# A change to a kernel

A Trainium2 kernel in Tile. Each change is traced through the code before it is run; then its result is given, and at the end why.

## The inputs

From the reference program:

~~~python
D_MODEL = 1024
BATCH = 1
SEQ = 2048
DEPTH = 1
N_MIXERS = 2
EPS = 1e-6
ATT_Q_HEADS = 16
ATT_KV_HEADS = 4
ATT_GROUP = ATT_Q_HEADS // ATT_KV_HEADS
ATT_HEAD_DIM = 64
WINDOW = 128
ATT_BLOCK = 128
REL_BUCKETS = 32
REL_MAX_DIST = 128
RET_HEADS = 4
RET_QK_DIM = D_MODEL // RET_HEADS
RET_V_DIM = 2 * RET_QK_DIM
RET_CHUNK = 128
ROPE_BASE = 10000.0
FFN_HIDDEN = -(-8 * D_MODEL // (3 * 256)) * 256
kernel_name = 'hybrid_swa_sink_retention_encoder'
_drawn_inputs = setup_inputs
def setup_inputs(seed: int = 0) -> dict:
    key = jax.random.key(seed)
    ks = jax.random.split(key, 20)
    D = D_MODEL
    n_att = (DEPTH + N_MIXERS - 1) // N_MIXERS
    n_ret = DEPTH // N_MIXERS
    f32 = jnp.float32
    def w(k, shape, fan_in, scale=1.0):
        return jax.random.normal(k, shape, f32) * (scale * fan_in ** -0.5)
    att_qkv_w = (ATT_Q_HEADS + 2 * ATT_KV_HEADS) * ATT_HEAD_DIM
    ret_in_w = 2 * RET_HEADS * RET_QK_DIM + 2 * RET_HEADS * RET_V_DIM
    gam = 1.0 - np.exp(np.linspace(math.log(1 / 32), math.log(1 / 512), RET_HEADS))
    base_logit = jnp.asarray(np.log(gam / (1.0 - gam)), f32)
    return {
        'x': jax.random.normal(ks[0], (BATCH, SEQ, D), f32),
        'c': jax.random.normal(ks[1], (BATCH, D), f32),
        'rel_bias': jax.random.normal(ks[2], (REL_BUCKETS, ATT_Q_HEADS), f32) * 0.5,
        'att_w_qkv': w(ks[3], (n_att, D, att_qkv_w), D),
        'att_w_o': w(ks[4], (n_att, ATT_Q_HEADS * ATT_HEAD_DIM, D), ATT_Q_HEADS * ATT_HEAD_DIM),
        'att_sink': jax.random.normal(ks[5], (n_att, ATT_Q_HEADS), f32),
        'ret_w_in': w(ks[6], (n_ret, D, ret_in_w), D),
        'ret_w_o': w(ks[7], (n_ret, RET_HEADS * RET_V_DIM, D), RET_HEADS * RET_V_DIM),
        'ret_decay_fwd': base_logit[None] + 0.1 * jax.random.normal(ks[8], (n_ret, RET_HEADS), f32),
        'ret_decay_bwd': base_logit[None] + 0.1 * jax.random.normal(ks[9], (n_ret, RET_HEADS), f32),
        'ada_w': w(ks[10], (DEPTH, D, 6 * D), D, 0.5),
        'ada_b': 0.02 * jax.random.normal(ks[11], (DEPTH, 6 * D), f32),
        'mix_norm_pre': 1.0 + 0.05 * jax.random.normal(ks[12], (DEPTH, D), f32),
        'mix_norm_post': 1.0 + 0.05 * jax.random.normal(ks[13], (DEPTH, D), f32),
        'ffn_norm_pre': 1.0 + 0.05 * jax.random.normal(ks[14], (DEPTH, D), f32),
        'ffn_norm_post': 1.0 + 0.05 * jax.random.normal(ks[15], (DEPTH, D), f32),
        'ffn_w_in': w(ks[16], (DEPTH, D, 2 * FFN_HIDDEN), D),
        'ffn_w_out': w(ks[17], (DEPTH, FFN_HIDDEN, D), FFN_HIDDEN),
    }
def setup_inputs(seed=0):
    import zlib
    import numpy as np
    out = dict(_drawn_inputs(seed))
    spreads = {}
    factors = {'att_sink': 8.0,
     'mix_norm_pre': 4.959,
     'mix_norm_post': 3.444,
     'ffn_norm_pre': 3.089,
     'ffn_norm_post': 4.093}
    for name, (base, spread) in spreads.items():
        noise = np.random.default_rng([zlib.crc32(name.encode()), seed]).standard_normal(out[name].shape)
        drawn = base * np.exp(spread * noise) if base else spread * noise
        out[name] = __import__('jax').numpy.asarray(drawn.astype(out[name].dtype))
    for name, factor in factors.items():
        out[name] = (out[name] * factor).astype(out[name].dtype)
    return out
~~~

## The kernel

This version passes the check below.

~~~python
from contextlib import ExitStack
import numpy as np
import concourse.bass as bass
import concourse.tile as tile
from concourse import mybir
from concourse._compat import with_exitstack
from concourse.masks import make_identity
F32 = mybir.dt.float32
F32R = mybir.dt.float32r
AF = mybir.ActivationFunctionType
ALU = mybir.AluOpType
PSUM = bass.MemoryType.PSUM
DRAM = bass.MemoryType.DRAM
P = 128
S = 2048
D = 1024
KT = D // P
CH = 512
NCH = S // CH
NB = S // P
JB = CH // P
HEADS = 16
KVH = 4
GRP = 4
DH = 64
WIN = 128
QKV_N = (HEADS + 2 * KVH) * DH
NQ = QKV_N // P
HID = 2816
HT = HID // P
PARTS = [3, 3, 3, 3, 3, 3, 2, 2]
HALF = 1024
CPH = HALF // CH
EPS = 1e-6
RLEN = 4 * P - 1
NBUCK = 32
NORD = [8, 9, 0, 1, 2, 3, 4, 10, 11, 5, 6, 7]
WAVE = 7
C1 = WAVE * P
C2 = QKV_N - C1
MM = 0.216
LAG = 2
FILL = 4.0
HOLD = 2
def f(ap):
    return ap.bitcast(F32)
def row(ap, n):
    return bass.AP(tensor=ap.tensor, offset=ap.offset, ap=[[0, P], [1, n]])
@with_exitstack
def encoder_layer(ctx, tc, a):
    nc = tc.nc
    out = a["out"]
    act, dve, pool, pe, sp = nc.scalar, nc.vector, nc.gpsimd, nc.tensor, nc.sync
    def open_pool(stack, name, bufs=1, side="left", space=None):
        kw = {"space": space} if space is not None else {"side": side}
        return stack.enter_context(tc.tile_pool(name=name, bufs=bufs, reuse_waits="tile", **kw) if space is not DRAM
                                   else tc.tile_pool(name=name, bufs=bufs, space=DRAM))
    const = open_pool(ctx, "const")
    dram = open_pool(ctx, "dram", space=DRAM)
    q_d = [[dram.tile([P, GRP, CH], F32, name=f"q_d{c}_{g}") for g in range(KVH)] for c in range(NCH)]
    k_d = [[dram.tile([P, 2, CH], F32, name=f"k_d{c}_{g}") for g in range(KVH)] for c in range(NCH)]
    v_d = [[dram.tile([P, JB, P], F32, name=f"v_d{c}_{g}") for g in range(KVH)] for c in range(NCH)]
    o_d = [[dram.tile([P, 2, 2, CH], F32, name=f"o_d{c}_{g}") for g in range(KVH)] for c in range(NCH)]
    x1_d = [dram.tile([P, KT, CH], F32, name=f"x1_d{c}") for c in range(NCH)]
    r2_d = [dram.tile([P, CH], F32, name=f"r2_d{c}") for c in range(NCH)]
    tab_d = dram.tile([HEADS, P, RLEN], F32, name="tab_d")
    mod = const.tile([P, 48], F32, name="mod")
    adab = const.tile([P, 48], F32, name="adab")
    gains = const.tile([P, 4, KT], F32, name="gains")
    nsink = const.tile([P, HEADS], F32, name="nsink")
    ones = const.tile([P, P], F32R, name="ones")
    ident = const.tile([P, P], F32, name="ident")
    epsc = const.tile([P, 1], F32, name="epsc")
    coef = const.tile([P, 4, KT], F32, name="coef")
    dve.memset(f(ones), 1.0 / D)
    dve.memset(epsc, EPS)
    make_identity(nc, ident)
    def rstd_of(pl, psp, ptag, acc, tag):
        hi = pl.tile([P, CH], F32R, tag="nhi", name=f"nhi{tag}")
        lo = pl.tile([P, CH], F32R, tag="nlo", name=f"nlo{tag}")
        dve.tensor_copy(hi, acc)
        dve.tensor_tensor(lo, acc, f(hi), ALU.subtract)
        ps = psp.tile([P, CH], F32, tag=ptag, name=f"nst{tag}")
        pe.matmul(ps, ones, hi, start=True, stop=False)
        pe.matmul(ps, ones, lo, start=False, stop=True)
        r = pl.tile([P, CH], F32, tag="nr", name=f"nr{tag}")
        t = pl.tile([P, CH], F32, tag="nsq", name=f"nt{tag}", bufs=2)
        act.activation(r, ps, AF.Ln, bias=epsc)
        act.activation(r, r, AF.Exp, scale=-0.5)
        act.activation(t, r, AF.Square)
        dve.scalar_tensor_tensor(t, ps, EPS, t, ALU.add, ALU.mult)
        dve.tensor_scalar(t, t, -0.5, 1.5, ALU.mult, ALU.add)
        dve.tensor_tensor(r, r, t, ALU.mult)
        return r
    def three(ps, w, h, first=False, last=False):
        pe.matmul(ps, w[0], h[0], start=first, stop=False)
        pe.matmul(ps, w[0], h[1], start=False, stop=False)
        pe.matmul(ps, w[1], h[0], start=False, stop=last)
    def split(hi, lo, src, eng):
        act.copy(hi, src)
        eng.tensor_tensor(lo, src, f(hi), ALU.subtract)
    com = ExitStack()
    xs = open_pool(com, "xs", 8)
    nrm = open_pool(com, "nrm")
    ev = open_pool(com, "ev", 2)
    hs = open_pool(com, "hs", 12)
    class Chunk:
        def __init__(self, c):
            self.c, self.hh = c, [None] * KT
            self.xt = [xs.tile([P, CH], F32, tag="x", name=f"x{c}_{k}") for k in range(KT)]
            for k in range(KT):
                sp.dma_start(self.xt[k], a["xT"][c, :, k, :])
        def squares(self, engs=(pool, dve)):
            c = self.c
            acc = nrm.tile([P, CH], F32, tag="nacc", name=f"nacc{c}")
            for k in range(KT):
                if k == 0:
                    act.activation(acc, self.xt[k], AF.Square)
                else:
                    sq = nrm.tile([P, CH], F32, tag="nsq", name=f"nsq{c}_{k}", bufs=2)
                    act.activation(sq, self.xt[k], AF.Square)
                    engs[k % 2].tensor_tensor(acc, acc, sq, ALU.add)
            self.acc = acc
        def norm(self, psp, ptag):
            self.r = rstd_of(nrm, psp, ptag, self.acc, f"a{self.c}")
        def h(self, k):
            xt, c = self.xt[k], self.c
            dve.tensor_tensor(xt, xt, self.r, ALU.mult)
            act.activation(xt, xt, AF.Identity, bias=mod[:, k:k + 1], scale=coef[:, 0, k:k + 1])
            hi = hs.tile([P, CH], F32R, tag="hi", name=f"hi{c}_{k}")
            lo = hs.tile([P, CH], F32R, tag="lo", name=f"lo{c}_{k}")
            split(hi, lo, xt, dve)
            self.hh[k] = (hi, lo)
    def evac(c, n, ps, psp, ptag):
        t = ev.tile([P, 2, CH], F32R, tag="e", name=f"e{c}_{n}")
        if n < KT:
            act.activation(t[:, 0], ps, AF.Copy, scale=DH ** -0.5)
            dve.scalar_tensor_tensor(t[:, 1], ps, DH ** -0.5, f(t[:, 0]), ALU.mult, ALU.subtract)
            for j in range(2):
                h = 2 * n + j
                dst = q_d[c][h // GRP].rearrange("(i d) h t -> d i h t", i=2)[:, :, h % GRP, :]
                sp.dma_start(dst, f(t[j * DH:(j + 1) * DH]))
        elif n < KT + 2:
            split(t[:, 0], t[:, 1], ps, dve)
            for j in range(2):
                for d in range(2):
                    sp.dma_start(k_d[c][2 * (n - KT) + j][d * DH:(d + 1) * DH], f(t[j * DH:(j + 1) * DH]))
        else:
            vt = ev.tile([P, CH], F32, tag="vt", name=f"vt{c}_{n}", bufs=1)
            act.copy(vt, ps)
            pv = psp.tile([P, CH], F32, tag=ptag, name=f"pvt{c}_{n}")
            for j in range(JB):
                pe.transpose(pv[:, j * P:(j + 1) * P], vt[:, j * P:(j + 1) * P], ident)
            t = t.rearrange("p a b -> p (a b)").rearrange("p (g j i d) -> p g j i d", g=2, j=JB, i=2)
            s = pv.rearrange("p (j g d) -> p g j d", j=JB, g=2)
            for g in range(2):
                act.copy(t[:, g, :, 0, :], s[:, g])
                dve.tensor_tensor(t[:, g, :, 1, :], s[:, g], f(t[:, g, :, 0, :]), ALU.subtract)
                sp.dma_start(v_d[c][2 * (n - KT - 2) + g], f(t[:, g].rearrange("p j i d -> p j (i d)")))
    with ExitStack() as pa:
        w1 = open_pool(pa, "w1", side="right")
        w2 = open_pool(pa, "w2", side="right")
        raws = open_pool(pa, "raws", 4, side="right")
        psA = open_pool(pa, "psA", 8, space=PSUM)
        ch0 = Chunk(0)
        cb = nrm.tile([P, D], F32, name="cb")
        sp.dma_start(cb, row(a["c"], D))
        sp.dma_start(adab, a["ada_b"])
        sp.dma_start(gains, a["gains"])
        act.activation(cb, cb, AF.Silu)
        tc.keep_in_program_order(act.preload_act_table_set("natural_log_exp_and_others"))
        def ada_tile(t, pl):
            w = pl.tile([P, D], F32, tag="raw", name=f"ada{t}")
            sp.dma_start(w, a["ada_w"][t])
            dve.tensor_tensor_reduce(w, w, cb, 1.0, adab[:, t:t + 1], ALU.mult, ALU.add, mod[:, t:t + 1])
        wres = {}
        def w_piece(k, i):
            pl, lo_c, n = ((w1, 0, C1), (w2, C1, C2))[i]
            w = raws.tile([P, D], F32, tag="raw", name=f"wqkv{k}_{i}")
            sp.dma_start(w[:, :n], a["w_qkv"][k, :, lo_c:lo_c + n])
            t = pl.tile([P, 2, n], F32R, name=f"w{i}_{k}")
            split(t[:, 0], t[:, 1], w[:, :n], pool)
            for j in range(n // P):
                wres[k, NORD[lo_c // P + j]] = (t[:, 0, j * P:(j + 1) * P], t[:, 1, j * P:(j + 1) * P])
            return t
        ch0.squares((dve, dve))
        ch0.norm(psA, "mm")
        pss = {n: psA.tile([P, CH], F32, tag="mm", name=f"psq0_{n}") for n in NORD[:WAVE]}
        pieces = {}
        for k in range(KT):
            ada_tile(8 + k, raws)
            ada_tile(k, raws)
            dve.scalar_tensor_tensor(coef[:, 0, k:k + 1], mod[:, 8 + k:9 + k], 1.0, gains[:, 0, k:k + 1],
                                     ALU.add, ALU.mult)
            pieces[k, 0] = w_piece(k, 0)
            ch0.h(k)
            for n in NORD[:WAVE]:
                three(pss[n], wres[k, n], ch0.hh[k], k == 0, k == KT - 1)
        for n in NORD[:WAVE]:
            evac(0, n, pss[n], psA, "mm")
        for k in range(KT):
            pieces[k, 1] = w_piece(k, 1)
        ch1 = Chunk(1)
        ch1.squares()
        def qkv_tile(ch, n):
            ps = psA.tile([P, CH], F32, tag="mm", name=f"psq{ch.c}_{n}")
            for k in range(KT):
                three(ps, wres[k, n], ch.hh[k], k == 0, k == KT - 1)
            evac(ch.c, n, ps, psA, "mm")
        for i, n in enumerate(NORD[WAVE:]):
            qkv_tile(ch0, n)
            if i == 1:
                ch1.norm(psA, "mm")
            if i >= 1:
                ch1.h(2 * i - 2)
                ch1.h(2 * i - 1)
        for i, n in enumerate(NORD):
            qkv_tile(ch1, n)
            if i == 0:
                ch2 = Chunk(2)
                ch2.squares()
            if i == 5:
                ch2.norm(psA, "mm")
            if 7 <= i < 11:
                ch2.h(2 * i - 14)
                ch2.h(2 * i - 13)
            if i == 0:
                sp.dma_start(nsink, row(a["sink"], HEADS))
                dve.tensor_scalar(nsink, nsink, -1.0, None, ALU.mult)
                rb = ev.tile([NBUCK + 1, HEADS], F32, tag="rb", name="rb", bufs=1)
                oh = raws.tile([P, D], F32, tag="raw", name="oh")[:NBUCK + 1, :RLEN]
                tb = nrm.tile([HEADS, CH], F32, tag="nacc", name="tb")[:, :RLEN]
                dve.memset(rb, 1.0)
                sp.dma_start(rb[:NBUCK], a["rel_bias"])
                sp.dma_start(oh, a["onehot"])
                pst = psA.tile([P, CH], F32, tag="mm", name="pst")
                pe.matmul(pst[:HEADS, :RLEN], rb, oh, start=True, stop=True)
                act.copy(tb, pst[:HEADS, :RLEN])
                sp.dma_start(tab_d, tb.rearrange("h (o r) -> h o r", o=1).to_broadcast([HEADS, P, RLEN]))
    att = ExitStack()
    qkv = open_pool(att, "qkv", 2, side="right")
    bp = open_pool(att, "bp", side="right")
    sm = open_pool(att, "sm", 4, side="right")
    pp = open_pool(att, "pp", LAG + 1, side="right")
    ptp = open_pool(att, "ptp", 4, side="right")
    ob = open_pool(att, "ob", 2, side="right")
    ws = open_pool(com, "ws", 2)
    ada_late = open_pool(com, "adal", 1)
    psF = open_pool(ctx, "psF", 2, space=PSUM)
    psS = open_pool(att, "psS", 3, space=PSUM)
    psT = open_pool(att, "psT", 2, space=PSUM)
    psV = open_pool(att, "psV", 1, space=PSUM)
    bias = {}
    def load_bias(g):
        bt = bp.tile([P, GRP, 3 * P], F32, name=f"bias{g}")
        t0 = tab_d[g * GRP:(g + 1) * GRP]
        sp.dma_start(bt, bass.AP(tensor=t0.tensor, offset=t0.offset + P - 1,
                                 ap=[[RLEN - 1, P], [P * RLEN, GRP], [1, 3 * P]]))
        bias[g] = bt
    loaded = {}
    def load_qkv(c, g):
        q = qkv.tile([P, GRP, CH], F32R, tag="q", name=f"q{c}_{g}")
        sp.dma_start(f(q), q_d[c][g])
        kk = qkv.tile([P, 2, 6 * P], F32R, tag="k", name=f"k{c}_{g}")
        v = qkv.tile([P, 6, P], F32R, tag="v", name=f"v{c}_{g}")
        if c > 0:
            sp.dma_start(f(kk[:, :, :P]), k_d[c - 1][g][:, :, CH - P:])
            sp.dma_start(f(v[:, 0]), v_d[c - 1][g][:, JB - 1])
        sp.dma_start(f(kk[:, :, P:P + CH]), k_d[c][g])
        sp.dma_start(f(v[:, 1:1 + JB]), v_d[c][g])
        if c < NCH - 1:
            sp.dma_start(f(kk[:, :, P + CH:]), k_d[c + 1][g][:, :, :P])
            sp.dma_start(f(v[:, 1 + JB]), v_d[c + 1][g][:, 0])
        loaded[c, g] = (q, kk, v)
    class Unit:
        def __init__(self, c, g, jb):
            self.c, self.g, self.jb = c, g, jb
            b = JB * c + jb
            self.j0 = 1 if b == 0 else 0
            self.j1 = 2 if b == NB - 1 else 3
            self.u = f"{b}_{g}"
            self.first = None
        def scores(self):
            g, jb, u, j0, j1 = self.g, self.jb, self.u, self.j0, self.j1
            n = (j1 - j0) * P
            q, kk, _ = loaded[self.c, g]
            pr = pp.tile([P, GRP, 3 * P + 1], F32, tag="pr", name=f"pr{u}")
            nm = sm.tile([P, GRP], F32, tag="nm", name=f"nm{u}")
            rs = sm.tile([P, GRP], F32, tag="rs", name=f"rs{u}")
            pool.tensor_scalar(pr[:, :, n], nsink[:, g * GRP:(g + 1) * GRP], 1.0, 1.0, ALU.mult, ALU.mult)
            for h in range(GRP):
                ps = psS.tile([P, CH], F32, tag="s", name=f"s{u}_{h}")
                for i in range(2):
                    m = pe.matmul(ps[:, :n], q[:, h, jb * P:(jb + 1) * P], kk[:, i, (jb + j0) * P:(jb + j1) * P],
                                  start=i == 0, stop=i == 1)
                    if h == i == 0:
                        self.first = m.ins
                hh = g * GRP + h
                dve.tensor_tensor_reduce(pr[:, h, :n], ps[:, :n], bias[g][:, h, j0 * P:j1 * P], -1.0,
                                         nsink[:, hh:hh + 1], ALU.add, ALU.min, nm[:, h:h + 1])
                act.activation(pr[:, h, :n + 1], pr[:, h, :n + 1], AF.Exp, bias=nm[:, h:h + 1], scale=-1.0,
                               accum_out=rs[:, h:h + 1])
            dve.reciprocal(rs, rs)
            for h in range(GRP):
                pool.tensor_scalar(pr[:, h, :n], pr[:, h, :n], rs[:, h:h + 1], 1.0, ALU.mult, ALU.mult)
            self.pr = pr
        def values(self):
            c, g, jb, u, j0, j1, pr = self.c, self.g, self.jb, self.u, self.j0, self.j1, self.pr
            v = loaded[c, g][2]
            po = psV.tile([P, CH], F32, tag="o", name=f"o{u}")
            for jj in range(j1 - j0):
                pt = psT.tile([P, CH], F32, tag="t", name=f"t{u}_{jj}")
                for h in range(GRP):
                    pe.transpose(pt[:, h * P:(h + 1) * P], pr[:, h, jj * P:(jj + 1) * P], ident)
                phi = ptp.tile([P, CH], F32R, tag="phi", name=f"phi{u}_{jj}")
                plo = ptp.tile([P, CH], F32R, tag="plo", name=f"plo{u}_{jj}")
                split(phi, plo, pt, dve)
                vv = v[:, jb + j0 + jj, :]
                pe.matmul(po, vv, phi, start=jj == 0, stop=False)
                pe.matmul(po, vv, plo, start=False, stop=jj == j1 - j0 - 1)
            low = ob.tile([DH, CH], F32, tag="low", name=f"low{u}")
            of = ob.tile([P, 2, P], F32, tag="of", name=f"of{u}")
            o2 = ob.tile([P, 2, 2, P], F32R, tag="o2", name=f"o2{u}")
            act.copy(low, po[DH:, :])
            lv = low.rearrange("p (t e q) -> p t e q", e=2, q=P)
            pv = po[:DH, :].rearrange("p (t e q) -> p t e q", e=2, q=P)
            for e in range(2):
                dve.tensor_tensor(of[e * DH:(e + 1) * DH], pv[:, :, e, :], lv[:, :, e, :], ALU.add)
            pool.tensor_scalar(o2[:, 0], of, 1.0, 1.0, ALU.mult, ALU.mult)
            pool.tensor_tensor(o2[:, 1], of, f(o2[:, 0]), ALU.subtract)
            sp.dma_start(o_d[c][g][:, :, :, jb * P:(jb + 1) * P], f(o2))
    def fill_qkv(ch, nxt):
        for i, n in enumerate([8, 9, 10, 11] + list(range(8))):
            raw = ws.tile([P, KT, P], F32, tag="raw", name=f"wsr{ch.c}_{n}")
            ni = NORD.index(n)
            sp.dma_start(raw, a["w_qkv"][:, :, ni * P:(ni + 1) * P].rearrange("k p c -> p k c"))
            w = ws.tile([P, 2, KT, P], F32R, tag="w", name=f"ws{ch.c}_{n}")
            split(w[:, 0], w[:, 1], raw, pool)
            ps = psF.tile([P, CH], F32, tag="mm", name=f"psq{ch.c}_{n}")
            for k in range(KT):
                if ch.hh[k] is None:
                    ch.h(k)
                three(ps, (w[:, 0, k], w[:, 1, k]), ch.hh[k], k == 0, k == KT - 1)
                yield 3 * MM
            evac(ch.c, n, ps, psF, "mm")
            if nxt is not None:
                if i == 0:
                    nxt = nxt()
                elif i == 1:
                    nxt.squares()
                elif i == 6:
                    nxt.norm(psF, "mm")
                elif i >= 8:
                    nxt.h(2 * i - 16)
                    nxt.h(2 * i - 15)
    class OProj:
        def __init__(self, c):
            self.c = c
        def fill(self, prev=None, hold=None):
            c = self.c
            o = []
            for g in range(KVH):
                t = op.tile([P, 2, 2, CH], F32R, tag="o", name=f"ol{c}_{g}")
                sp.dma_start(f(t), o_d[c][g])
                o.append(t)
            acc = yp.tile([P, CH], F32, tag="nacc", name=f"yacc{c}", bufs=2)
            self.acc, self.ys = acc, []
            for n in range(KT):
                raw = wop.tile([P, KT, P], F32, tag="raw", name=f"wor{c}_{n}")
                sp.dma_start(raw, a["w_o"][n])
                w = wop.tile([P, 2, KT, P], F32R, tag="w", name=f"wo{c}_{n}")
                split(w[:, 0], w[:, 1], raw, (pool, dve)[n % 2])
                ps = psF.tile([P, CH], F32, tag="mm", name=f"py{c}_{n}")
                for k in range(KT):
                    t = o[k // 2]
                    with ExitStack() as st:
                        while hold is not None and n >= KT - HOLD and hold() is None:
                            yield None
                        if hold is not None and n >= KT - HOLD and k == 0:
                            st.enter_context(tc.issue_after(hold()))
                        three(ps, (w[:, 0, k], w[:, 1, k]), (t[:, 0, k % 2], t[:, 1, k % 2]), k == 0, k == KT - 1)
                    yield 3 * MM
                y = yp.tile([P, CH], F32, tag="y", name=f"y{c}_{n}", bufs=11)
                act.copy(y, ps)
                self.ys.append(y)
                if n == 0:
                    act.activation(acc, ps, AF.Square)
                else:
                    sq = yp.tile([P, CH], F32, tag="nsq", name=f"ysq{c}_{n}", bufs=2)
                    act.activation(sq, ps, AF.Square)
                    pool.tensor_tensor(acc, acc, sq, ALU.add)
                if prev is not None:
                    prev.finish(n)
            self.o = None
        def finish(self, step):
            c = self.c
            if step == 0:
                self.r = rstd_of(yp, psF, "mm", self.acc, f"o{c}")
            elif 1 <= step < 5:
                if step == 1:
                    self.acc = yp.tile([P, CH], F32, tag="nacc", name=f"xacc{c}", bufs=2)
                acc = self.acc
                for k in (2 * step - 2, 2 * step - 1):
                    xr = yp.tile([P, CH], F32, tag="xr", name=f"xr{c}_{k}", bufs=3)
                    sp.dma_start(xr, a["xT"][c, :, k, :])
                    y = self.ys[k]
                    dve.tensor_tensor(y, y, self.r, ALU.mult)
                    dve.scalar_tensor_tensor(xr, y, coef[:, 1, k:k + 1], xr, ALU.mult, ALU.add)
                    sp.dma_start(x1_d[c][:, k, :], xr)
                    if k == 0:
                        act.activation(acc, xr, AF.Square)
                    else:
                        sq = yp.tile([P, CH], F32, tag="nsq", name=f"xsq{c}_{k}", bufs=2)
                        act.activation(sq, xr, AF.Square)
                        pool.tensor_tensor(acc, acc, sq, ALU.add)
            elif step == 6:
                sp.dma_start(r2_d[c], rstd_of(yp, psF, "mm", self.acc, f"x{c}"))
    def fillers_qkv():
        box = {}
        def third():
            box[3] = Chunk(3)
            return box[3]
        yield from fill_qkv(ch2, third)
        yield from fill_qkv(box[3], None)
    def fillers_o():
        prev = None
        for c in range(NCH - 1):
            oproj[c] = OProj(c)
            yield from oproj[c].fill(prev, (lambda: units[-1].first) if c == NCH - 2 else None)
            prev = oproj[c]
    oproj = {}
    class Budget:
        def __init__(self, gen):
            self.gen, self.due = gen, 0.0
        def pull(self, t):
            self.due += t
            while self.gen is not None and self.due > 0:
                try:
                    t = next(self.gen)
                    if t is None:
                        self.due = 0.0
                        return
                    self.due -= t
                except StopIteration:
                    self.gen = None
        def drain(self):
            self.pull(1e9)
    units = [Unit(c, g, jb) for c in range(NCH) for g in range(KVH) for jb in range(JB)]
    half = len(units) // 2
    fill = Budget(fillers_qkv())
    load_qkv(0, 0)
    load_bias(0)
    for g in range(1, KVH):
        load_bias(g)
    oend = ExitStack()
    op = wop = yp = None
    for i, un in enumerate(units):
        if i == half:
            fill.drain()
            dve.tensor_tensor(coef[:, 1, :], mod[:, 16:24], gains[:, 1, :], ALU.mult)
            dve.scalar_tensor_tensor(coef[:, 2, :], mod[:, 32:40], 1.0, gains[:, 2, :], ALU.add, ALU.mult)
            dve.tensor_tensor(coef[:, 3, :], mod[:, 40:48], gains[:, 3, :], ALU.mult)
            com.close()
            wop = open_pool(oend, "wop", 2)
            op = open_pool(oend, "op", 6)
            yp = open_pool(oend, "yp")
            fill = Budget(fillers_o())
        un.scores()
        if un.jb == 0 and i + JB < len(units):
            nx = units[i + JB]
            load_qkv(nx.c, nx.g)
        if i < half:
            ada_tile(16 + i, ada_late)
        if i >= LAG:
            units[i - LAG].values()
        fill.pull(FILL)
    for un in units[-LAG:]:
        un.values()
    fill.drain()
    att.close()
    ffn = ExitStack()
    h2 = open_pool(ffn, "h2", 16, side="right")
    xf = open_pool(ffn, "xf", 4, side="right")
    wi = open_pool(ffn, "wi", 3, side="right")
    psI = open_pool(ffn, "psI", 4, space=PSUM)
    psY = open_pool(ffn, "psY", 2, space=PSUM)
    def build_h(c):
        hh = []
        r = xf.tile([P, CH], F32, tag="r", name=f"fr{c}", bufs=1)
        sp.dma_start(r, r2_d[c])
        for k in range(KT):
            xt = xf.tile([P, CH], F32, tag="x", name=f"fx{c}_{k}")
            sp.dma_start(xt, x1_d[c][:, k, :])
            dve.tensor_tensor(xt, xt, r, ALU.mult)
            act.activation(xt, xt, AF.Identity, bias=mod[:, 24 + k:25 + k], scale=coef[:, 2, k:k + 1])
            hi = h2.tile([P, CH], F32R, tag="hi", name=f"fhi{c}_{k}")
            lo = h2.tile([P, CH], F32R, tag="lo", name=f"flo{c}_{k}")
            split(hi, lo, xt, dve)
            hh.append((hi, lo))
        return hh
    last_o = OProj(NCH - 1)
    gen = last_o.fill(oproj[NCH - 2])
    for _ in range(12):
        next(gen)
    hh = [build_h(c) for c in range(CPH)]
    for _ in gen:
        pass
    for step in range(KT):
        last_o.finish(step)
    oend.close()
    tp = open_pool(ffn, "tp", 1)
    gp = open_pool(ffn, "gp", 7)
    wo = open_pool(ffn, "wo", 4)
    nrm = open_pool(ffn, "nrm3")
    yp = open_pool(ffn, "y3", 16)
    def load_in(half, t):
        raw = wi.tile([P, KT, P], F32, tag="raw", name=f"wir{half}_{t}", bufs=2)
        sp.dma_start(raw, a["w_in"][t])
        wh = wi.tile([P, KT, P], F32R, tag="wh", name=f"wih{half}_{t}")
        wl = wi.tile([P, KT, P], F32R, tag="wl", name=f"wil{half}_{t}")
        split(wh, wl, raw, dve)
        return wh, wl
    def in_pair(half, t, hh):
        wa = load_in(half, t)
        wb = load_in(half, HT + t)
        gs = []
        for c in range(CPH):
            pab = []
            for w, nm in ((wa, "a"), (wb, "b")):
                ps = psI.tile([P, CH], F32, tag="in", name=f"p{nm}{half}_{t}_{c}")
                for k in range(KT):
                    three(ps, (w[0][:, k, :], w[1][:, k, :]), hh[c][k], k == 0, k == KT - 1)
                pab.append(ps)
            sl = tp.tile([P, CH], F32, tag="sl", name=f"sl{half}_{t}_{c}")
            act.activation(sl, pab[0], AF.Silu)
            dve.tensor_tensor(sl, sl, pab[1], ALU.mult)
            gh = gp.tile([P, CH], F32R, tag="gh", name=f"gh{half}_{t}_{c}")
            gl = gp.tile([P, CH], F32R, tag="gl", name=f"gl{half}_{t}_{c}")
            split(gh, gl, sl, dve)
            gs.append((gh, gl))
        return gs
    def load_out(half, t):
        raw = wo.tile([P, D], F32, tag="raw", name=f"wur{half}_{t}", bufs=1)
        sp.dma_start(raw, a["w_out"][t])
        wh = wo.tile([P, D], F32R, tag="wh", name=f"wuh{half}_{t}")
        wl = wo.tile([P, D], F32R, tag="wl", name=f"wul{half}_{t}")
        split(wh, wl, raw, dve)
        return wh, wl
    def out_part(half, pi, ts_, gs, y):
        w = [load_out(half, t) for t in ts_]
        for c in range(CPH):
            for n in range(KT):
                ps = psY.tile([P, CH], F32, tag="y", name=f"pz{half}_{pi}_{c}_{n}")
                for i in range(len(ts_)):
                    cols = slice(n * P, (n + 1) * P)
                    three(ps, (w[i][0][:, cols], w[i][1][:, cols]), gs[i][c], i == 0, i == len(ts_) - 1)
                if pi == 0:
                    yt = yp.tile([P, CH], F32, tag="y", name=f"yf{half}_{c}_{n}")
                    act.copy(yt, ps)
                    y[c][n] = yt
                else:
                    dve.tensor_tensor(y[c][n], y[c][n], ps, ALU.add)
            if pi == len(PARTS) - 1:
                finish(half, c, y[c])
    def finish(half, c, y):
        cc = half * CPH + c
        acc = nrm.tile([P, CH], F32, tag="nacc", name=f"zacc{cc}")
        for k in range(KT):
            if k == 0:
                act.activation(acc, y[k], AF.Square)
            else:
                sq = nrm.tile([P, CH], F32, tag="nsq", name=f"zsq{cc}_{k}", bufs=2)
                act.activation(sq, y[k], AF.Square)
                (dve if k % 2 else pool).tensor_tensor(acc, acc, sq, ALU.add)
        r = rstd_of(nrm, psF, "mm", acc, f"z{cc}")
        for k in range(KT):
            xr = xf.tile([P, CH], F32, tag="x", name=f"zx{cc}_{k}")
            sp.dma_start(xr, x1_d[cc][:, k, :])
            dve.tensor_tensor(y[k], y[k], r, ALU.mult)
            dve.scalar_tensor_tensor(xr, y[k], coef[:, 3, k:k + 1], xr, ALU.mult, ALU.add)
            sp.dma_start(out[cc, :, k, :], xr)
    pend = None
    for hf in range(S // HALF):
        if hf:
            hh = [build_h(hf * CPH + c) for c in range(CPH)]
        y = [[None] * KT for _ in range(CPH)]
        t = 0
        for pi, np_ in enumerate(PARTS):
            ts_ = list(range(t, t + np_))
            t += np_
            gs = []
            for i, tt in enumerate(ts_):
                gs.append(in_pair(hf, tt, hh))
                if i == 0 and pend is not None:
                    out_part(*pend)
                    pend = None
            pend = (hf, pi, ts_, gs, y)
    out_part(*pend)
    ffn.close()
def _bucket(n):
    for lim, b in ((8, n), (12, 8), (16, 9), (23, 10), (32, 11), (46, 12), (64, 13), (91, 14)):
        if n < lim:
            return b
    return 15
def _onehot():
    t = np.zeros((NBUCK + 1, RLEN), np.float32)
    for i in range(RLEN):
        rel = i - (2 * P - 1)
        t[_bucket(abs(rel)) + (NBUCK // 2 if rel > 0 else 0), i] = 1.0
        if abs(rel) > WIN:
            t[NBUCK, i] = -1e30
    return t
def kernel(x, c, rel_bias, att_w_qkv, att_w_o, att_sink, ret_w_in, ret_w_o, ret_decay_fwd, ret_decay_bwd,
           ada_w, ada_b, mix_norm_pre, mix_norm_post, ffn_norm_pre, ffn_norm_post, ffn_w_in, ffn_w_out):
    import concourse.bacc as _bacc
    from concourse.bass_utils import run_bass_kernel_spmd as _run
    def tiles(w):
        w = np.asarray(w)
        return w.reshape(w.shape[0] // P, P, w.shape[1] // P, P).transpose(2, 1, 0, 3)
    def cols(v):
        return np.asarray(v).reshape(-1, P).T
    arrays = {
        "xT": np.asarray(x)[0].reshape(NCH, CH, KT, P).transpose(0, 3, 2, 1),
        "c": np.asarray(c),
        "rel_bias": np.asarray(rel_bias),
        "onehot": _onehot(),
        "sink": np.asarray(att_sink),
        "w_qkv": np.asarray(att_w_qkv)[0].reshape(KT, P, NQ, P)[:, :, NORD].reshape(KT, P, QKV_N),
        "w_o": tiles(att_w_o[0]),
        "ada_w": np.asarray(ada_w)[0].T.reshape(6 * KT, P, D),
        "ada_b": cols(ada_b[0]),
        "gains": np.stack([cols(v[0]) for v in (mix_norm_pre, mix_norm_post, ffn_norm_pre, ffn_norm_post)], axis=1),
        "w_in": tiles(ffn_w_in[0]),
        "w_out": np.asarray(ffn_w_out)[0].reshape(HT, P, D),
    }
    arrays = {k: np.ascontiguousarray(v) for k, v in arrays.items()}
    nc = _bacc.Bacc("TRN2", target_bir_lowering=False, num_devices=1, dynamic_dma_scratch_size=1024)
    aps = {k: nc.dram_tensor(k, v.shape, F32, kind="ExternalInput").ap() for k, v in arrays.items()}
    aps["out"] = nc.dram_tensor("out", (NCH, P, KT, CH), F32, kind="ExternalOutput").ap()
    with tile.TileContext(nc, schedule_with_timeline_sim=True) as tc:
        encoder_layer(tc, aps)
    r = _run(nc, [arrays], core_ids=[0])
    o = r.results[0]["out"]
    return np.ascontiguousarray(o.transpose(0, 3, 2, 1)).reshape(1, S, D)
~~~

## The check

Each version is built for the chip and then run in the instruction-level simulator with its race detector on. The run must end, and the outputs must be finite and agree with the reference within bounds. A version can fail by a data race, a semaphore race, a deadlock, NaN or inf, wrong values, a read of memory that it has not written, or a refusal by the build. The simulator fills memory that was never written with NaN and refuses most reads of bytes that still belong to an earlier tile. Tile gives a tile its slot at its first write; tiles of one tag take their slots in the order in which the code first writes them, while other ready work may be reordered; a deadlock over slots is found when the kernel is built.

## Change 1, to the kernel above

~~~diff
--- before.py
+++ after.py
@@ -28,7 +28,6 @@
 NQ = QKV_N // P
 HID = 2816
 HT = HID // P
-PARTS = [3, 3, 3, 3, 3, 3, 2, 2]
 HALF = 1024
 CPH = HALF // CH
 EPS = 1e-6
@@ -40,8 +39,8 @@
 C2 = QKV_N - C1
 MM = 0.216
 LAG = 2
-FILL = 4.0
-HOLD = 2
+FILL = 2.0
+HOLD = 4
 def f(ap):
     return ap.bitcast(F32)
 def row(ap, n):
@@ -62,6 +61,7 @@
     v_d = [[dram.tile([P, JB, P], F32, name=f"v_d{c}_{g}") for g in range(KVH)] for c in range(NCH)]
     o_d = [[dram.tile([P, 2, 2, CH], F32, name=f"o_d{c}_{g}") for g in range(KVH)] for c in range(NCH)]
     x1_d = [dram.tile([P, KT, CH], F32, name=f"x1_d{c}") for c in range(NCH)]
+    g_d = [[dram.tile([P, CH], F32, name=f"g_d{c}_{t}") for t in range(HT)] for c in range(NCH)]
     r2_d = [dram.tile([P, CH], F32, name=f"r2_d{c}") for c in range(NCH)]
     tab_d = dram.tile([HEADS, P, RLEN], F32, name="tab_d")
     mod = const.tile([P, 48], F32, name="mod")
@@ -76,15 +76,16 @@
     dve.memset(epsc, EPS)
     make_identity(nc, ident)
     def rstd_of(pl, psp, ptag, acc, tag):
-        hi = pl.tile([P, CH], F32R, tag="nhi", name=f"nhi{tag}")
-        lo = pl.tile([P, CH], F32R, tag="nlo", name=f"nlo{tag}")
+        n = acc.shape[1]
+        hi = pl.tile([P, CH], F32R, tag="nhi", name=f"nhi{tag}")[:, :n]
+        lo = pl.tile([P, CH], F32R, tag="nlo", name=f"nlo{tag}")[:, :n]
         dve.tensor_copy(hi, acc)
         dve.tensor_tensor(lo, acc, f(hi), ALU.subtract)
-        ps = psp.tile([P, CH], F32, tag=ptag, name=f"nst{tag}")
+        ps = psp.tile([P, CH], F32, tag=ptag, name=f"nst{tag}")[:, :n]
         pe.matmul(ps, ones, hi, start=True, stop=False)
         pe.matmul(ps, ones, lo, start=False, stop=True)
-        r = pl.tile([P, CH], F32, tag="nr", name=f"nr{tag}")
-        t = pl.tile([P, CH], F32, tag="nsq", name=f"nt{tag}", bufs=2)
+        r = pl.tile([P, CH], F32, tag="nr", name=f"nr{tag}")[:, :n]
+        t = pl.tile([P, CH], F32, tag="nsq", name=f"nt{tag}", bufs=2)[:, :n]
         act.activation(r, ps, AF.Ln, bias=epsc)
         act.activation(r, r, AF.Exp, scale=-0.5)
         act.activation(t, r, AF.Square)
@@ -100,10 +101,10 @@
         act.copy(hi, src)
         eng.tensor_tensor(lo, src, f(hi), ALU.subtract)
     com = ExitStack()
+    hs = open_pool(com, "hs", 12)
+    ev = open_pool(com, "ev", 2)
+    nrm = open_pool(com, "nrm")
     xs = open_pool(com, "xs", 8)
-    nrm = open_pool(com, "nrm")
-    ev = open_pool(com, "ev", 2)
-    hs = open_pool(com, "hs", 12)
     class Chunk:
         def __init__(self, c):
             self.c, self.hh = c, [None] * KT
@@ -461,9 +462,9 @@
             dve.scalar_tensor_tensor(coef[:, 2, :], mod[:, 32:40], 1.0, gains[:, 2, :], ALU.add, ALU.mult)
             dve.tensor_tensor(coef[:, 3, :], mod[:, 40:48], gains[:, 3, :], ALU.mult)
             com.close()
+            yp = open_pool(oend, "yp")
             wop = open_pool(oend, "wop", 2)
             op = open_pool(oend, "op", 6)
-            yp = open_pool(oend, "yp")
             fill = Budget(fillers_o())
         un.scores()
         if un.jb == 0 and i + JB < len(units):
@@ -478,125 +479,212 @@
         un.values()
     fill.drain()
     att.close()
-    ffn = ExitStack()
-    h2 = open_pool(ffn, "h2", 16, side="right")
-    xf = open_pool(ffn, "xf", 4, side="right")
-    wi = open_pool(ffn, "wi", 3, side="right")
-    psI = open_pool(ffn, "psI", 4, space=PSUM)
-    psY = open_pool(ffn, "psY", 2, space=PSUM)
-    def build_h(c):
-        hh = []
-        r = xf.tile([P, CH], F32, tag="r", name=f"fr{c}", bufs=1)
-        sp.dma_start(r, r2_d[c])
-        for k in range(KT):
-            xt = xf.tile([P, CH], F32, tag="x", name=f"fx{c}_{k}")
-            sp.dma_start(xt, x1_d[c][:, k, :])
-            dve.tensor_tensor(xt, xt, r, ALU.mult)
-            act.activation(xt, xt, AF.Identity, bias=mod[:, 24 + k:25 + k], scale=coef[:, 2, k:k + 1])
-            hi = h2.tile([P, CH], F32R, tag="hi", name=f"fhi{c}_{k}")
-            lo = h2.tile([P, CH], F32R, tag="lo", name=f"flo{c}_{k}")
-            split(hi, lo, xt, dve)
-            hh.append((hi, lo))
-        return hh
     last_o = OProj(NCH - 1)
-    gen = last_o.fill(oproj[NCH - 2])
-    for _ in range(12):
-        next(gen)
-    hh = [build_h(c) for c in range(CPH)]
-    for _ in gen:
+    for _ in last_o.fill(oproj[NCH - 2]):
         pass
     for step in range(KT):
         last_o.finish(step)
+    ffn = ExitStack()
+    hA = open_pool(ffn, "hA", KT // 2, side="right")
+    tmp = open_pool(ffn, "tmp", 10, side="right")
+    wi = [open_pool(ffn, "wi0", side="right"), None]
     oend.close()
-    tp = open_pool(ffn, "tp", 1)
-    gp = open_pool(ffn, "gp", 7)
-    wo = open_pool(ffn, "wo", 4)
-    nrm = open_pool(ffn, "nrm3")
-    yp = open_pool(ffn, "y3", 16)
-    def load_in(half, t):
-        raw = wi.tile([P, KT, P], F32, tag="raw", name=f"wir{half}_{t}", bufs=2)
-        sp.dma_start(raw, a["w_in"][t])
-        wh = wi.tile([P, KT, P], F32R, tag="wh", name=f"wih{half}_{t}")
-        wl = wi.tile([P, KT, P], F32R, tag="wl", name=f"wil{half}_{t}")
-        split(wh, wl, raw, dve)
-        return wh, wl
-    def in_pair(half, t, hh):
-        wa = load_in(half, t)
-        wb = load_in(half, HT + t)
-        gs = []
-        for c in range(CPH):
-            pab = []
-            for w, nm in ((wa, "a"), (wb, "b")):
-                ps = psI.tile([P, CH], F32, tag="in", name=f"p{nm}{half}_{t}_{c}")
-                for k in range(KT):
-                    three(ps, (w[0][:, k, :], w[1][:, k, :]), hh[c][k], k == 0, k == KT - 1)
-                pab.append(ps)
-            sl = tp.tile([P, CH], F32, tag="sl", name=f"sl{half}_{t}_{c}")
-            act.activation(sl, pab[0], AF.Silu)
-            dve.tensor_tensor(sl, sl, pab[1], ALU.mult)
-            gh = gp.tile([P, CH], F32R, tag="gh", name=f"gh{half}_{t}_{c}")
-            gl = gp.tile([P, CH], F32R, tag="gl", name=f"gl{half}_{t}_{c}")
-            split(gh, gl, sl, dve)
-            gs.append((gh, gl))
-        return gs
-    def load_out(half, t):
-        raw = wo.tile([P, D], F32, tag="raw", name=f"wur{half}_{t}", bufs=1)
-        sp.dma_start(raw, a["w_out"][t])
-        wh = wo.tile([P, D], F32R, tag="wh", name=f"wuh{half}_{t}")
-        wl = wo.tile([P, D], F32R, tag="wl", name=f"wul{half}_{t}")
-        split(wh, wl, raw, dve)
-        return wh, wl
-    def out_part(half, pi, ts_, gs, y):
-        w = [load_out(half, t) for t in ts_]
-        for c in range(CPH):
-            for n in range(KT):
-                ps = psY.tile([P, CH], F32, tag="y", name=f"pz{half}_{pi}_{c}_{n}")
-                for i in range(len(ts_)):
-                    cols = slice(n * P, (n + 1) * P)
-                    three(ps, (w[i][0][:, cols], w[i][1][:, cols]), gs[i][c], i == 0, i == len(ts_) - 1)
-                if pi == 0:
-                    yt = yp.tile([P, CH], F32, tag="y", name=f"yf{half}_{c}_{n}")
-                    act.copy(yt, ps)
-                    y[c][n] = yt
-                else:
-                    dve.tensor_tensor(y[c][n], y[c][n], ps, ALU.add)
-            if pi == len(PARTS) - 1:
-                finish(half, c, y[c])
-    def finish(half, c, y):
-        cc = half * CPH + c
-        acc = nrm.tile([P, CH], F32, tag="nacc", name=f"zacc{cc}")
-        for k in range(KT):
-            if k == 0:
-                act.activation(acc, y[k], AF.Square)
+    hB = open_pool(ffn, "hB", KT // 2, side="right")
+    wi[1] = open_pool(ffn, "wi1")
+    psC = open_pool(ffn, "psC", 2, space=PSUM)
+    K2 = KT // 2
+    def temp(name):
+        return tmp.tile([P, CH], F32, tag="t", name=name)
+    class Half:
+        def __init__(self, hf):
+            self.hf, self.ops = hf, {n: [None] * K2 for n in ("b11", "t2", "b21", "t3", "t1", "t4", "b22")}
+            self.r = []
+            for j in range(CPH):
+                r = tmp.tile([P, CH], F32, tag="r", name=f"fr{hf}_{j}", bufs=2)
+                sp.dma_start(r, r2_d[hf * CPH + j])
+                self.r.append(r)
+        def base(self, k, j, st):
+            c = self.hf * CPH + j
+            xt = temp(f"fx{c}_{k}_{st}")
+            sp.dma_start(xt, x1_d[c][:, k, :])
+            pool.tensor_tensor(xt, xt, self.r[j], ALU.mult)
+            act.activation(xt, xt, AF.Identity, bias=mod[:, 24 + k:25 + k], scale=coef[:, 2, k:k + 1])
+            return xt
+        def put(self, name, k, src):
+            t = (hA if name in ("b11", "t2") else hB).tile([P, 2, CH], F32R, tag=name, name=f"h{name}{self.hf}_{k}")
+            split(t[:, 0], t[:, 1], src, dve)
+            self.ops[name][k] = (t[:, 0], t[:, 1])
+        def t12(self, k, st, b11, b12, b22):
+            t1 = temp(f"ft1{self.hf}_{k}_{st}")
+            t2 = temp(f"ft2{self.hf}_{k}_{st}")
+            dve.tensor_tensor(t1, b12, b11, ALU.subtract)
+            dve.tensor_tensor(t2, b22, t1, ALU.subtract)
+            return t1, t2
+        def first(self, k):
+            b11, b12, b22 = self.base(k, 0, 0), self.base(k, 1, 0), self.base(K2 + k, 1, 0)
+            self.put("b11", k, b11)
+            self.put("t2", k, self.t12(k, 0, b11, b12, b22)[1])
+        def second(self, k):
+            b11, b12 = self.base(k, 0, 1), self.base(k, 1, 1)
+            b21, b22 = self.base(K2 + k, 0, 1), self.base(K2 + k, 1, 1)
+            self.put("b21", k, b21)
+            t1, t2 = self.t12(k, 1, b11, b12, b22)
+            t3 = temp(f"ft3{self.hf}_{k}")
+            dve.tensor_tensor(t3, b22, b12, ALU.subtract)
+            self.put("t3", k, t3)
+            self.put("t1", k, t1)
+            t4 = temp(f"ft4{self.hf}_{k}")
+            dve.tensor_tensor(t4, b21, t2, ALU.subtract)
+            self.put("t4", k, t4)
+            self.put("b22", k, b22)
+    class Hidden:
+        STEPS = (("a11", "b11", 1), ("s2", "t2", 2), ("a12", "b21", 1), ("s3", "t3", 2), ("s1", "t1", 3),
+                 ("a22", "t4", 2), ("s4", "b22", 3))
+        def __init__(self, half, t):
+            self.half, self.t, self.u = half, t, f"{half.hf}_{t}"
+            pl = wi[t % 2]
+            raw = pl.tile([P, 2, KT * P], F32, tag="raw", name=f"wir{self.u}")
+            sp.dma_start(raw[:, 0], a["w_in"][t].rearrange("p k c -> p (k c)"))
+            sp.dma_start(raw[:, 1], a["w_in"][HT + t].rearrange("p k c -> p (k c)"))
+            kc = K2 * P
+            a11, a12, a21, a22 = raw[:, 0, :kc], raw[:, 0, kc:], raw[:, 1, :kc], raw[:, 1, kc:]
+            sm_ = {n: pl.tile([P, kc], F32, tag=n, name=f"{n}_{self.u}") for n in ("s1", "s2", "s4")}
+            sm_["s3"] = a21
+            pool.tensor_tensor(sm_["s1"], a21, a22, ALU.add)
+            pool.tensor_tensor(sm_["s2"], sm_["s1"], a11, ALU.subtract)
+            pool.tensor_tensor(sm_["s3"], a11, a21, ALU.subtract)
+            pool.tensor_tensor(sm_["s4"], a12, sm_["s2"], ALU.subtract)
+            src = dict(sm_, a11=a11, a12=a12, a22=a22)
+            self.w = {}
+            for n, _, _ in self.STEPS:
+                w = pl.tile([P, 2, K2, P], F32R, tag="w", bufs=7, name=f"w{n}_{self.u}")
+                split(w[:, 0].rearrange("p k c -> p (k c)"), w[:, 1].rearrange("p k c -> p (k c)"), src[n], dve)
+                self.w[n] = w
+            self.ps = {}
+        def step(self, i):
+            an, bn, b = self.STEPS[i]
+            w, h, u = self.w[an], self.half.ops[bn], self.u
+            first = b not in self.ps
+            if first:
+                self.ps[b] = psC.tile([P, CH], F32, tag=f"b{b}", name=f"pc{b}_{u}")
+            ps = self.ps[b]
+            for k in range(K2):
+                three(ps, (w[:, 0, k], w[:, 1, k]), h[k], first and k == 0, k == K2 - 1)
+            if i == 0:
+                self.p1 = temp(f"p1_{u}")
+                act.copy(self.p1, ps)
+            elif i == 1:
+                self.u2 = temp(f"u2_{u}")
+                dve.tensor_tensor(self.u2, ps, self.p1, ALU.add)
+            elif i == 2:
+                self.a0 = temp(f"a0_{u}")
+                act.activation(self.a0, ps, AF.Silu)
+            elif i == 3:
+                self.u3 = temp(f"u3_{u}")
+                dve.tensor_tensor(self.u3, ps, self.p1, ALU.add)
+            elif i == 4:
+                dve.tensor_tensor(self.u3, ps, self.u3, ALU.add)
+            elif i == 5:
+                dve.tensor_tensor(self.p1, ps, self.p1, ALU.add)
+                self.gate(0, self.a0, self.p1)
             else:
-                sq = nrm.tile([P, CH], F32, tag="nsq", name=f"zsq{cc}_{k}", bufs=2)
-                act.activation(sq, y[k], AF.Square)
-                (dve if k % 2 else pool).tensor_tensor(acc, acc, sq, ALU.add)
-        r = rstd_of(nrm, psF, "mm", acc, f"z{cc}")
-        for k in range(KT):
-            xr = xf.tile([P, CH], F32, tag="x", name=f"zx{cc}_{k}")
-            sp.dma_start(xr, x1_d[cc][:, k, :])
-            dve.tensor_tensor(y[k], y[k], r, ALU.mult)
-            dve.scalar_tensor_tensor(xr, y[k], coef[:, 3, k:k + 1], xr, ALU.mult, ALU.add)
-            sp.dma_start(out[cc, :, k, :], xr)
-    pend = None
+                dve.tensor_tensor(self.u2, ps, self.u2, ALU.add)
+                act.activation(self.u2, self.u2, AF.Silu)
+                self.gate(1, self.u2, self.u3)
+        def gate(self, j, sa, b):
+            pool.tensor_tensor(sa, sa, b, ALU.mult)
+            sp.dma_start(g_d[self.half.hf * CPH + j][self.t], sa)
+    half = Half(0)
+    for k in range(K2):
+        half.first(k)
+    for k in range(K2):
+        half.second(k)
     for hf in range(S // HALF):
-        if hf:
-            hh = [build_h(hf * CPH + c) for c in range(CPH)]
-        y = [[None] * KT for _ in range(CPH)]
-        t = 0
-        for pi, np_ in enumerate(PARTS):
-            ts_ = list(range(t, t + np_))
-            t += np_
-            gs = []
-            for i, tt in enumerate(ts_):
-                gs.append(in_pair(hf, tt, hh))
-                if i == 0 and pend is not None:
-                    out_part(*pend)
-                    pend = None
-            pend = (hf, pi, ts_, gs, y)
-    out_part(*pend)
+        for t in range(HT - 2):
+            hid = Hidden(half, t)
+            for i in range(7):
+                hid.step(i)
+        pair = [Hidden(half, t) for t in range(HT - 2, HT)]
+        nxt = Half(hf + 1) if hf + 1 < S // HALF else None
+        for i in range(7):
+            for hid in pair:
+                hid.step(i)
+            if nxt is not None and 1 <= i < 1 + K2:
+                nxt.first(i - 1)
+        if nxt is not None:
+            for k in range(K2):
+                nxt.second(k)
+        half = nxt
     ffn.close()
+    gp = open_pool(ctx, "gp", 28, side="right")
+    gr = open_pool(ctx, "gr", 3, side="right")
+    wo = open_pool(ctx, "wo")
+    yp = open_pool(ctx, "y3")
+    psY = open_pool(ctx, "psY", 4, space=PSUM)
+    H2 = HT // 2
+    def load_g(c, t):
+        raw = gr.tile([P, CH], F32, tag="raw", name=f"gr{c}_{t}")
+        sp.dma_start(raw, g_d[c][t])
+        g = gp.tile([P, 2, CH], F32R, tag="g", name=f"g{c}_{t}")
+        split(g[:, 0], g[:, 1], raw, dve)
+        return g
+    def load_out(c, n):
+        ws_ = []
+        for i in range(2):
+            raw = wo.tile([P, H2 * P], F32, tag="raw", bufs=2, name=f"wur{c}_{n}_{i}")
+            sp.dma_start(raw, a["w_out"][n, :, i * H2:(i + 1) * H2].rearrange("p k c -> p (k c)"))
+            w = wo.tile([P, 2, H2, P], F32R, tag="w", bufs=3, name=f"wu{c}_{n}_{i}")
+            split(w[:, 0].rearrange("p k c -> p (k c)"), w[:, 1].rearrange("p k c -> p (k c)"), raw, (dve, pool)[i])
+            ws_.append(w)
+        return ws_
+    class Out:
+        def __init__(self, c):
+            self.c, self.ys = c, []
+            self.g = [load_g(c, t) for t in range(HT)]
+            self.acc = yp.tile([P, CH], F32, tag="nacc", name=f"zacc{c}", bufs=2)
+        def tile(self, n, parts=1):
+            c = self.c
+            w = load_out(c, n)
+            y = yp.tile([P, CH], F32, tag="y", name=f"z{c}_{n}", bufs=11)
+            self.ys.append(y)
+            sq = self.acc
+            if n:
+                sq = yp.tile([P, CH], F32, tag="nsq", name=f"zsq{c}_{n}", bufs=2)
+            for p in range(parts):
+                cols = slice(p * CH // parts, (p + 1) * CH // parts)
+                ps = psY.tile([P, CH], F32, tag="y", name=f"pz{c}_{n}_{p}")[:, :CH // parts]
+                for t in range(HT):
+                    wt, gt = w[t // H2], self.g[t]
+                    three(ps, (wt[:, 0, t % H2], wt[:, 1, t % H2]), (gt[:, 0, cols], gt[:, 1, cols]), t == 0, t == HT - 1)
+                act.activation(sq[:, cols], ps, AF.Square)
+                act.copy(y[:, cols], ps)
+                if n:
+                    dve.tensor_tensor(self.acc[:, cols], self.acc[:, cols], sq[:, cols], ALU.add)
+                if parts > 1:
+                    self.norm(cols)
+                    for k in range(KT):
+                        self.residual(k, cols, (pool, dve)[k % 3 > 0])
+        def norm(self, cols=slice(0, CH)):
+            self.r = rstd_of(yp, psF, "mm", self.acc[:, cols], f"z{self.c}_{cols.start}")
+        def residual(self, k, cols=slice(0, CH), eng=dve):
+            c, y = self.c, self.ys[k]
+            xr = yp.tile([P, CH], F32, tag="xr", name=f"zx{c}_{k}_{cols.start}", bufs=8)
+            sp.dma_start(xr[:, cols], x1_d[c][:, k, cols])
+            eng.tensor_tensor(y[:, cols], y[:, cols], self.r, ALU.mult)
+            dve.scalar_tensor_tensor(xr[:, cols], y[:, cols], coef[:, 3, k:k + 1], xr[:, cols], ALU.mult, ALU.add)
+            (sp, act)[k % 2].dma_start(out[c, :, k, cols], xr[:, cols])
+    prev = None
+    for c in range(NCH):
+        o = Out(c)
+        for n in range(KT):
+            o.tile(n, 2 if c == NCH - 1 and n == KT - 1 else 1)
+            if prev is not None:
+                if n == 0:
+                    prev.norm()
+                elif n < 5:
+                    prev.residual(2 * n - 2)
+                    prev.residual(2 * n - 1)
+        prev = o
 def _bucket(n):
     for lim, b in ((8, n), (12, 8), (16, 9), (23, 10), (32, 11), (46, 12), (64, 13), (91, 14)):
         if n < lim:
@@ -631,7 +719,7 @@
         "ada_b": cols(ada_b[0]),
         "gains": np.stack([cols(v[0]) for v in (mix_norm_pre, mix_norm_post, ffn_norm_pre, ffn_norm_post)], axis=1),
         "w_in": tiles(ffn_w_in[0]),
-        "w_out": np.asarray(ffn_w_out)[0].reshape(HT, P, D),
+        "w_out": tiles(ffn_w_out[0]),
     }
     arrays = {k: np.ascontiguousarray(v) for k, v in arrays.items()}
     nc = _bacc.Bacc("TRN2", target_bir_lowering=False, num_devices=1, dynamic_dma_scratch_size=1024)
~~~

### Trace

1. The diff, in order.
   - `PARTS` goes. `FILL` changes from 4.0 to 2.0 and `HOLD` from 2 to 4, which alters how filler work is interleaved with attention units.
   - `g_d` adds DRAM tiles.
   - `rstd_of` slices its tiles to `n` columns.
   - The `com` pools open in another order, as do `yp`, `wop` and `op`.
   - The first FFN matmul becomes a seven-product scheme: pools `hA`, `hB`, `tmp`, `wi0`, `wi1`, and PSUM `psC` with tags b1 to b3.
   - The second FFN matmul becomes `Out`: pools `gp`, `gr`, `wo`, `y3` and `psY`. `w_out` is laid out by `tiles`.

2. `rstd_of`: with a whole [128, 512] `acc`, n is 512 and nothing moves. In the split last tile n is 256, and `hi`, `lo`, `ps`, `r` and `t` are all cut alike. It closes.

3. Pool order and the attention-phase space. `com.close()` closes the left-side pools last to first in either order. The totals do not change, since the same pools are open together.

4. FFN-in space, in bytes. `hA` takes 2·4·4096 = 32768. `tmp` takes 10·2048 + 2·2048 = 24576. Each `wi` takes 8192 + 3·2048 + 7·4096 = 43008, twice 86016. `hB` takes 5·4·4096 = 81920. The sum is 225280, and the constants add about 1760, giving 227040. The attention phase of the passing kernel holds `com` 92224, `ws` 24576, `adal` 4096, right side about 104800 and constants 1760, or 227456. The new phase is smaller, and 227040 plus the 1024 scratch stays under the 229376 that the Trainium skill's SBUF page gives as active. The output phase takes 114688 + 6144 + 45056 + 53248 + 1760 = 220896. PSUM holds psF 2 + psC 6 = 8 banks, later 2 + 4.

5. Algebra of the seven products. With P1 = a11·b11, P6 = s2·t2, P7 = s3·t3 and P5 = s1·t1, bank b1 yields P1, then P1 + a12·b21, which is C11. `u2` = P6 + P1. `u3` = P6 + P7 + P1, then + P5, which is C22. `t4` is `b21 - t2`, the negated form, so step 5 adds and gives C21. Step 6 gives P5 + s4·b22 + u2 = C12. The gates pair C11 with C21 for chunk 0 and C12 with C22 for chunk 1. `s3` overwrites `a21` only after `s1` has read it. The values are right.

6. Can the mid-group reads and the restarts with `start=False` spoil a bank? Step 0 starts bank b1 and step 2 adds to it on the same columns. The Trainium skill's PSUM page says that `last_mm` has no observable effect and that a synchronised read of a partial sum is allowed. It closes.

7. Does `tmp` tag t deadlock at ten slots? In the pair, p1, u2, a0 and u3 for two tiles hold 8 after i = 3. `nxt.first(2)` then takes b11 and b12, and b22 waits. Steps 4 to 6 write no new t tile and need nothing of `nxt`; step 5 releases p1 and a0. `hA` slots b11 and t2 are free after the pair's steps 0 and 1. `second` writes 8 in all. No cycle appears.

8. Output stage. `tiles(ffn_w_out[0])` has shape (8, 128, 22, 128), so `a["w_out"][n, :, 0:11]` is [128, 11, 128] and index `t % H2` matches. The y tag peaks at 10 of 11. Tag g has 28 slots for 22 per chunk, and later loads wait on earlier matmuls. The pool engine touches only SBUF.

9. `FILL` now. The attention loop calls, per unit and in this order, `un.scores()`, `load_qkv(nx.c, nx.g)` when `un.jb == 0`, then `fill.pull(FILL)`. The writes of `k_d` and `v_d` for chunks 2 and 3 come only from `fill_qkv`, whose `evac` runs as the generator is pulled. Question: is every DRAM tile written in the code before its load?

10. Each yield is 3·0.216 = 0.648, and a projection tile is 8 yields. Its `evac` runs on the next call after its eighth yield.
    - Unit 12 loads (1, 0), which reads `k_d[2]` and `v_d[2]`. Twelve pulls have gone by, 24.0 in all, so 38 yields (37·0.648 = 23.976 is still short). Tiles 8, 9, 10 and 11 are evacuated by call 33. This load is covered.
    - Units 16, 20 and 24 load (1, 1) to (1, 3), with more yields done. Covered.
    - Unit 28 loads (2, 0). Pulls 0 to 27 sum to 56.0. 86·0.648 = 55.728 and 87·0.648 = 56.376, so exactly 87 yields are done.

11. `load_qkv(2, 0)` has c = 2 < NCH - 1 and runs `sp.dma_start(f(kk[:, :, P + CH:]), k_d[c + 1][g][:, :, :P])` and `v_d[c + 1][g][:, 0]`, that is `k_d[3][0]` and `v_d[3][0]`. Its own `q_d[2][0]` comes from tiles 0 and 1, evacuated by call 49, and is present. Chunk 2 needs 96 yields in all, so at 87 `fill_qkv(box[3], None)` has not begun. `k_d[3][0]` would be written at call 105 and `v_d[3][0]` at call 121.

12. Does anything else write them first? Part A evacuates only chunks 0 and 1. `fill.drain()` runs at `i == half`, 32, which is four units after the load. With 4.0 the count at unit 28 was 112.0, 173 yields, past 121, so the old value covered this. The new one does not. Tile takes dependencies from the order of the code, so the read has no earlier write to wait for, and the later write can at most wait behind the read.

13. The remaining budget places. `fillers_o` with 2.0 runs later, so `o_d[0]` and `o_d[1]` are written before use. Chunk 2's fill starts only in the final drain, after the last `values()`. `HOLD` = 4 then finds `units[-1].first` set. These close.

14. Weighing. The FFN rewrite holds up on algebra, space and slots. The order fault in steps 10 to 12 depends on fixed arithmetic, not on a schedule: unit 28 loads halo keys and values of chunk 3 from DRAM tiles that nothing has written. The forecast is a read of memory never written, met at that load, before NaN could reach an output.

Verdict before the run: it reads memory that it has not written, or goes out of bounds (chance of passing: 4 in 100).

### Result

The version produced NaN or inf.

~~~text
NonfiniteError: k_d3_0_88 has 32768 nan elements, 100%
~~~

## Trying a fix

Steps 9 to 12 found it: `k_d3_0_88` is `k_d[3][0]`, whose 128 columns read for unit 28's halo load are all unwritten. By the code's shapes, 128 partitions by two planes by 128 columns give the message's 32768 elements.

~~~diff
--- before.py
+++ after.py
@@ -475,5 +475,5 @@
         if i >= LAG:
             units[i - LAG].values()
-        fill.pull(FILL)
+        fill.pull(2 * FILL if i < half else FILL)
     for un in units[-LAG:]:
         un.values()
~~~

Before unit 28's load, 28 pulls of 4.0 give 112.0, hence 173 calls, past the 121 that `k_d[3][0]` and `v_d[3][0]` need. The first half regains the passing kernel's interleaving; the second keeps `FILL` at 2.0 and `HOLD` at 4. No tile or space is added. The remaining risk is a fault in the rewritten FFN that the early stop hid, though its algebra, slots and orders hold when recounted. Chance of passing: 87 in 100.

The patched version stopped with an error in the simulator.

~~~text
RuntimeError: I-9158: start=False matmul into pc1_0_0_9128 outside an open accumulation group in that PSUM bank (none started, already stopped, or the data belongs to another group): missing start=True?
~~~

### A second try, on top of the first

The first fault is gone: the run now reaches the FFN, where a fault that it hid shows. `pc1_0_0` is bank b1 of half 0, tile 0; 9128 is the name's suffix and I-9158 the refused matmul. Step 0 ends its group with `k == K2 - 1` as stop. At step 2 `first` is false, so `three` sends start=False into that stopped group. Step 6 of the trace cleared this wrongly. Steps 3, 5 and 6 restart b2 and b3 alike. Each product must open its own group, and the sums carried by the banks must move to SBUF. Deferring stop would leave reads inside open groups; closed groups avoid them. P1 + P6 + P7 then lives in `p1`, and P1 + P6 + P5 in `u2`.

~~~diff
--- before.py
+++ after.py
@@ -570,5 +570,5 @@
             ps = self.ps[b]
             for k in range(K2):
-                three(ps, (w[:, 0, k], w[:, 1, k]), h[k], first and k == 0, k == K2 - 1)
+                three(ps, (w[:, 0, k], w[:, 1, k]), h[k], k == 0, k == K2 - 1)
             if i == 0:
                 self.p1 = temp(f"p1_{u}")
@@ -579,10 +579,12 @@
             elif i == 2:
                 self.a0 = temp(f"a0_{u}")
-                act.activation(self.a0, ps, AF.Silu)
+                dve.tensor_tensor(self.a0, ps, self.p1, ALU.add)
+                act.activation(self.a0, self.a0, AF.Silu)
             elif i == 3:
+                dve.tensor_tensor(self.p1, ps, self.u2, ALU.add)
+            elif i == 4:
                 self.u3 = temp(f"u3_{u}")
                 dve.tensor_tensor(self.u3, ps, self.p1, ALU.add)
-            elif i == 4:
-                dve.tensor_tensor(self.u3, ps, self.u3, ALU.add)
+                dve.tensor_tensor(self.u2, ps, self.u2, ALU.add)
             elif i == 5:
                 dve.tensor_tensor(self.p1, ps, self.p1, ALU.add)
~~~

Every product now starts and stops its own group; a restart waits for the bank's readers. The gates receive P1 + P2, P1 + P6 + P7 + a22·t4, P1 + P6 + P5 + P3 and P1 + P6 + P7 + P5. No tile is added, and `u3` is first written one step later, with at most four `tmp` slots per hidden tile as before. Slot order and a later fault in the output stage are the remaining risks, both small. Chance of passing: 88 in 100.

The patched version passed the check.

The run confirms both patches together; the group patch was not run without the pacing patch, and nothing was run on a chip. Together they cure the faults. Given up are `FILL`'s cut over the first half of the units and the additions inside the banks; each hidden tile takes two more `dve` adds. Stopping only at a bank's last product was not tried; it would leave reads inside open groups. "Cleared this wrongly" holds for the check only.

## Why change 1 failed

The rule comes from the order of the code: a DRAM tile must be written, in that order, before the load that reads it, because a producer traced after the read leaves no earlier write for the read to wait on. Before the change, the larger `FILL` put chunk 3's key and value evacuations ahead of the halo load.

The second rule comes from the simulator, as its message puts it for matmuls like this kernel's: one with start=False must fall in an accumulation group still open in its bank. By the Trainium skill's PSUM page, `last_mm` closes nothing on the chip, so the additions that step 6 describes would have held there. In the earlier FFN each PSUM tile took one group and was read after its stop.

A chip would be harmed by the first fault: it would take whatever bytes the DRAM tile holds as the keys, and likewise the values, to the right of chunk 2's last block for the first four heads (not run).

The trace in hindsight. Steps 10 to 12 decided the first failure, with step 9 posing the question, and their counts hold. Step 14 had the place and cause right, while the verdict named a read of unwritten memory and the check recorded NaN or inf.

Step 6 was wrong for the check: it rested on what the chip does with the stop flag and did not ask whether the simulator takes start=False after a stop. The trace named no second fault, and the early NaN hid this one. The patched version passes with the products of step 5, though it adds them in SBUF, so the in-bank form of the additions was never run to its end.

To carry over. When a change can move the write of a DRAM tile behind its load in the order of the code, check each such pair. Where a budget paces generator work between fixed loads, count the yields finished before each load, including halo reads of the next chunk, and compare them with the call that writes each tile read. Where a bank takes several products, also check that each start=False matmul falls in a group started in that bank and not yet stopped.
